# A change to a kernel

A Trainium2 kernel in raw Bass. Each change is traced through the code before it is run; then its result is given, and at the end why.

## The inputs

From the reference program:

~~~python
D_MODEL = 2048
BATCH = 1
SEQ = 512
DEPTH = 1
CHUNK = 64
N_PREV_CHUNKS = 8
BAND = N_PREV_CHUNKS + 1
REL_CLIP = 128
A_HEADS = 8
A_HEAD_DIM = 128
A_WIDTH = A_HEADS * A_HEAD_DIM
LRU_WIDTH = 512
LRU_BLOCKS = 8
LRU_BLOCK_DIM = LRU_WIDTH // LRU_BLOCKS
CONV_WIDTH = 4
LRU_C = 8.0
N_MEM = 256
C_HEADS = 4
C_HEAD_DIM = 128
C_WIDTH = C_HEADS * C_HEAD_DIM
MIX_WIDTH = A_WIDTH + LRU_WIDTH + C_WIDTH
IN_WIDTH = 3 * A_WIDTH + 2 * LRU_WIDTH + C_WIDTH
N_BRANCHES = 3
PEER_HEADS = 8
N_KEYS = 128
N_EXPERTS = N_KEYS * N_KEYS
PEER_QDIM = 256
PEER_HALF = PEER_QDIM // 2
PEER_TOPK = 16
TOK_BLOCK = 128
EPS = 1e-6
NEG = -1e30
kernel_name = "hybrid_chunk_attn_rglru_memxattn_peer"
~~~

The reference program's inputs, by name, type and shape:

~~~text
x: float32 [1, 512, 2048]
mem: float32 [1, 256, 2048]
norm1_g: float32 [2048]
w_in: float32 [2048, 4608]
attn_q_norm_g: float32 [128]
attn_k_norm_g: float32 [128]
rel_bias: float32 [8, 257]
conv_w: float32 [4, 512]
conv_b: float32 [512]
lru_wa: float32 [8, 64, 64]
lru_ba: float32 [512]
lru_wx: float32 [8, 64, 64]
lru_bx: float32 [512]
lru_lambda: float32 [512]
mem_norm_g: float32 [2048]
w_mem_kv: float32 [2048, 1024]
xq_norm_g: float32 [128]
xk_norm_g: float32 [128]
w_gate: float32 [2048, 6144]
b_gate: float32 [6144]
w_branch: float32 [2048, 2048]
w_o: float32 [2048, 2048]
norm2_g: float32 [2048]
w_peer_q: float32 [2048, 2048]
peer_keys: float32 [8, 2, 128, 128]
peer_u: float32 [16384, 2048]
peer_v: float32 [16384, 2048]
~~~

## The kernel

This version passes the check below. Parts that the changes do not touch are left out, as marked.

~~~python
from contextlib import ExitStack
import concourse.bass as bass
import numpy as np
from concourse import mybir
F32 = mybir.dt.float32
U32 = mybir.dt.uint32
F32R = mybir.dt.float32r
ALU = mybir.AluOpType
ACT = mybir.ActivationFunctionType
AX_X = mybir.AxisListType.X
P = 128
D = 2048
KC = D // P
S = 512
TT = S // P
MEM = 256
MT = MEM // P
CHUNK = 64
HA = 8
HC = 4
DH = 128
LC = 4
TAPS = 4
CLIP = 128
NREL = 2 * CLIP + 1
EXT = 3 * P
PH = 8
NKEYS = 128
TOPK = 16
JG = 8
NG = NKEYS // JG
ND = S - P
TG = TT - 1
TB = 32
NTB = ND // TB
HT = TB // 4
PAIRS = PH * TOPK
EPS = 1e-6
NEG = -1e30
LOWEST = -3.0e38
SCALE = float(DH) ** -0.5
SLOTS = 4
T_MK = 0
T_MV = T_MK + HC
T_QK = T_MV + 4
N_QK = 2 * HA + HC
T_LRU = T_QK + N_QK
T_V = T_LRU + 2 * LC
T_MIX = T_V + 8
T_WO = T_MIX + 4 * KC
T_PQ = T_WO + KC
S_LRU = T_LRU - T_QK
S_V = T_V - T_QK
S_MIX = T_MIX - T_QK
S_WO = S_MIX + 3 * KC
T_EXP = T_PQ + 2 * PH
class Steps:
    def __init__(self, eng, sem):
        self.eng, self.sem, self.start, self.n, self.turn, self.per = eng, sem, 0, 0, None, 0
    def loop(self, turn, per):
        self.start, self.n, self.turn, self.per = self.start + self.n, 0, turn, per
    def end(self, turns):
        assert self.n == self.per, (self.n, self.per)
        self.start, self.n, self.turn = self.start + turns * self.per, 0, None
    def did(self, ins):
        ins.then_inc(self.sem, 1)
        self.n += 1
        return self.n
    def wait(self, n=None):
        n = self.start + (self.n if n is None else n)
        self.eng.wait_ge(self.sem, n if self.turn is None else self.turn * self.per + n)
def hybrid_block(nc, x_t, mem_t, g1, g2, gmem, head_g, w_memk, w_memv, w_qk, w_lru_in, w_v, rel_rev,
                 lru_w, lru_vec, w_mix, b_gate, w_o, w_pq, keys, w_exp, u_rows, v_rows, out_t):
    ctx = ExitStack()
    with ctx:
        def sb(name, shape, dt=F32):
            return ctx.enter_context(nc.sbuf_tensor(name, shape, dt))
        def sem(name):
            return ctx.enter_context(nc.semaphore(name))
        ones = sb("ones", [P, P])
        ident = sb("ident", [P, P])
# ... lines 82 to 86 left out
        sp = sb("sp", [P, 6, LC])
        eps = sb("eps", [P, 1])
        rext = sb("rext", [HA, EXT])
        smax = sb("smax", [P, TT])
        nmax = sb("nmax", [P, TT])
        ssum = sb("ssum", [P, TT])
        rinv = sb("rinv", [P, TT])
        QM, KV, QC, GL, XL = 0, 4096, 12288, 14336, 16384
        MK, MV, TZ, Z = 18448, 19472, 20496, 22544
        base = -(-nc.sbuf_base // 64) * 64
        def place(name, kib, dims, dt=F32):
            return nc.alloc_sbuf_tensor_at(name, [P, *dims], dt, offset=base + int(kib * 1024))
# ... lines 99 to 126 left out
        def at(offset, *dims):
            n = int(np.prod(dims))
            v = arena[:, offset:offset + n]
            if len(dims) == 1:
                return v
            names = "abcd"[:len(dims)]
            return v.rearrange(f"p ({' '.join(names)}) -> p {' '.join(names)}", **dict(zip(names[1:], dims[1:])))
# ... lines 134 to 136 left out
        qT = at(QM, HA, S)
        kT = at(KV, HA, S)
        vA = at(KV + 4096, TT, HA * DH)
        qkc = at(QC, HC, S)
        gl = at(GL, LC, S)
        xl = at(XL, LC, S + TAPS - 1)
        mk = at(MK, HC, MEM)
        mv = at(MV, MT, HC * DH)
# ... lines 145 to 150 left out
        la = at(TZ + 1024, S)
        lr = at(TZ + 1536, S)
        tb = at(TZ, HA, 2 * P)
        s_sb = at(Z, TT, S)
        pT = [at(Z + 2048 + (0, 512, 896, 1152)[kt], (TT - kt) * P) for kt in range(TT)]
        pTc = [at(Z + 2048 + 512 * kt, S) for kt in range(MT)]
        qs = at(XL, S)
        vs = at(XL + 512, TT, DH)
        merged = at(KV, KC, S)
        sig = at(Z, 3, S)
        prod = at(Z + 1536, 3, S)
# ... lines 162 to 181 left out
        grec = at(MV + 64, TT * PH)
        routeT = at(XL, 3, ND)
        bank = [ctx.enter_context(nc.psum_tensor(f"bank{i}", [P, S], F32)) for i in range(8)]
        rel_dram = nc.dram_tensor("rel_ext", [P, HA, EXT], F32)
        table_dram = nc.dram_tensor("tables", [NTB, P, NKEYS * TB], F32).ap()
        slot_in = [sem(f"slot_in{i}") for i in range(SLOTS)]
        tile_done = sem("tile_done")
# ... lines 189 to 208 left out
            sem("rel_in"), sem("rel_filled"), sem("rel_out"), sem("bias_in"), sem("bias_ok"))
        class Attention:
            def __init__(self, n):
                self.staged = sem(f"{n}_staged")
                self.scores = sem(f"{n}_scores")
                self.taken = sem(f"{n}_taken")
                self.shifted = sem(f"{n}_shifted")
                self.exped = sem(f"{n}_exped")
                self.probs = sem(f"{n}_probs")
                self.turned = sem(f"{n}_turned")
                self.probsT = sem(f"{n}_probsT")
                self.mixed = sem(f"{n}_mixed")
                self.out = sem(f"{n}_out")
        at_a, at_c = Attention("band"), Attention("cross")
# ... lines 223 to 242 left out
        out_done = sem("out_done")
        wait_held, pool_held = sem("wait_held"), sem("pool_held")
        dve_step, pool_step = sem("dve_step"), sem("pool_step")
        def head_place(t, k):
            return arena[:, bass.ds((4 * t + k) * S + (t // 4) * (QC - 2 * HA * S), S)]
        def landed(eng, tile, turn=None, per=0):
            n = 16 * (tile // SLOTS + 1)
            eng.wait_ge(slot_in[tile % SLOTS], n if turn is None else turn * (16 * (per // SLOTS)) + n)
        block = ctx.enter_context(nc.Block())
        @block.sync
        def _(sync):
            def load(tile, src, turn=None, per=0):
                if tile >= SLOTS or turn is not None:
                    n = tile - SLOTS + 1
                    sync.wait_ge(tile_done, n if turn is None else turn * per + n)
                slot = ring[tile % SLOTS][:, :, :].rearrange("p a b -> p (a b)")
                sync.dma_start(slot, src).then_inc(slot_in[tile % SLOTS], 16)
            def row(w, n):
                return w[bass.ds(n, 1)].rearrange("a p n -> p (a n)")
            sync.dma_start(memT, mem_t).then_inc(mem_in, 16)
# ... lines 263 to 269 left out
            def load_half(slot, src):
                sync.dma_start(ring[slot][:, :, :].rearrange("p a b -> p (a b)"), src).then_inc(pair_in[slot], 16)
            for k in range(2):
                sync.wait_ge(tile_done, T_MV + k + 1)
                load_half(k, w_qk[k])
            def load_pairs(w, split, first, turns):
                with sync.Fori(0, turns) as t:
                    for k in range(2):
                        sync.wait_ge(quarter_lo, 8 * t + 4 * (split + k + 1))
                        load_half(k, row(w, 2 * t + first + k))
# ... lines 280 to 298 left out
            def load_raw(m, src):
                sync.wait_ge(split_lo, m - 1)
                sync.dma_start(ring[m_slot][:, :, :].rearrange("p a b -> p (a b)"), src).then_inc(raw_in[m_slot], 16)
# ... lines 302 to 327 left out
        def _(pool):
            nc.gpsimd.memset(ident[:, :], 0.0).then_inc(pool_step, 1)
            pool.iota(iota[:, :], [[1, P]], base=0, channel_multiplier=0,
                      allow_small_or_imprecise_dtypes=True).then_inc(const_made, 1)
            pool.wait_ge(pool_step, 1)
            pool.affine_select(out=ident[:, :], in_=ident[:, :], compare_op=ALU.not_equal, fill=1.0, base=0,
                               pattern=[[-1, P]], channel_multiplier=1).then_inc(const_made, 1)
            nc.gpsimd.memset(xl[:, :, 0:TAPS - 1], 0.0).then_inc(xl_zero, 1)
            nc.gpsimd.memset(lw, 0.0).then_inc(lw_zero, 1)
            def low_part(slot, number):
                for q in range(4):
                    part = slice(4 * q, 4 * q + 4)
                    pool.wait_ge(quarter_hi, 4 * number + q + 1)
                    nc.gpsimd.tensor_tensor(p_lo[:, part, :], ring[slot][:, part, :], p_hi[:, part, :].bitcast(F32),
                                            ALU.subtract).then_inc(quarter_lo, 1)
# ... lines 343 to 345 left out
            low_part(0, S_MIX)
            pool.wait_ge(lru_ok, LC)
            pool.wait_ge(head_ok, HC + N_QK)
            pool.wait_ge(v_copied, MT + 2 * TT)
            with pool.Fori(0, HA) as h:
                pool.wait_ge(at_a.mixed, h)
                nc.gpsimd.tensor_copy(qs, qT[:, bass.ds(h, 1), :].rearrange("p a s -> p (a s)")).then_inc(at_a.staged, 1)
                nc.gpsimd.tensor_copy(vs, vA[:, :, bass.ds(h * DH, DH)]).then_inc(at_a.staged, 1)
            with pool.Fori(0, HC) as h:
                pool.wait_ge(at_c.mixed, h)
                pool.wait_ge(at_a.mixed, HA)
                nc.gpsimd.tensor_copy(qs, qkc[:, bass.ds(h, 1), :].rearrange("p a s -> p (a s)")).then_inc(at_c.staged, 1)
                nc.gpsimd.tensor_copy(vs[:, 0:MT, :], mv[:, :, bass.ds(h * DH, DH)]).then_inc(at_c.staged, 1)
            with pool.Fori(0, KC) as c:
                for slot, k in ((1, 1), (0, 2), (0, 3)):
                    low_part(slot, 3 * c + S_MIX + k)
            pool.wait_ge(merged_ok, KC)
            nc.gpsimd.memset(sumsq, 0.0).then_inc(x2_sum, 1)
            def add_square(c):
                pool.wait_ge(x2_ok, c + 1)
                pool.wait_ge(x2_sum, c + 1)
                xk = xT[:, bass.ds(c, 1), :].rearrange("p a s -> p (a s)")
                nc.gpsimd.tensor_tensor(sqx, xk, xk, ALU.mult).then_inc(x2_sq, 1)
                pool.wait_ge(x2_sq, c + 1)
                nc.gpsimd.tensor_tensor(sumsq, sumsq, sqx, ALU.add).then_inc(x2_sum, 1)
            with pool.Fori(0, KC // 2 - 1) as t:
                for k in range(2):
# ... lines 373 to 377 left out
            with pool.Fori(0, PH) as t:
                for b in range(2):
                    pool.wait_ge(split_hi, 2 * t + b + 1)
                    nc.gpsimd.tensor_tensor(w_lo[b][:, :, :], ring[b][:, :, :], w_hi[b][:, :, :].bitcast(F32),
                                            ALU.subtract).then_inc(split_lo, 1)
            for number, rows in enumerate((u_rows, v_rows)):
                with pool.Fori(0, PAIRS // 2) as t:
                    for b in range(2):
                        pool.wait_ge(gath_free, 2 * t + b + 1 + number * PAIRS)
                        nc.gpsimd.tensor_copy(g_col[b][:, :], g_idx[:, bass.ds(2 * t + b, 1)]).then_inc(gath_col, 1)
                        pool.wait_ge(gath_col, 2 * t + b + 1 + number * PAIRS)
                        pool.sem_inc(pool_held, 1)
                        pool.indirect_dma_start(grow[b][:, :], None, rows, bass.IndirectOffsetOnAxis(g_col[b][:, :], 0)
                                                ).then_inc(gath_in[b], 16)
        @block.scalar
        def _(act_e):
            def f(out, in_, func=ACT.Copy, **kw):
                return nc.scalar.activation(out, in_, func, **kw)
# ... lines 396 to 412 left out
            def head_root(n, width, number):
                act_e.wait_ge(head_ss, number)
                f(rt[n % 2][:, 0:width], bank[4 + n % 2][:, 0:width], ACT.Sqrt, scale=1.0 / DH,
                  bias=eps[:, 0:1]).then_inc(head_rt, 1)
# ... lines 417 to 436 left out
            def high_part(slot, number, tiles, used, quarters=range(4)):
                act_e.wait_ge(pair_in[slot], 16 * tiles)
                for q in quarters:
                    if q < 3:
                        act_e.wait_ge(part_used, 3 * number + q - 2)
                    else:
                        act_e.wait_ge(tile_done, used)
                    part = slice(4 * q, 4 * q + 4)
                    f(p_hi[:, part, :], ring[slot][:, part, :]).then_inc(quarter_hi, 1)
# ... lines 446 to 462 left out
            def two_ahead(n):
                high_part(n % 2, n + 2 - T_QK, (n - T_QK) // 2 + 2, n + 2)
# ... lines 465 to 474 left out
            act_e.wait_ge(lam_abs, 1)
            f(sp[:, 1, :], sp[:, 0, :], ACT.Exp, scale=-1.0).then_inc(lam_exp, 1)
            for half in range(2):
                for n in range(3):
                    two_ahead(T_V + 4 * half + n)
                act_e.wait_ge(tile_done, T_V + 4 * half + 4)
                for m in range(TT):
                    f(vA[:, m, 512 * half:512 * half + 512], bank[4 * (1 - half) + m][:, :]).then_inc(v_copied, 1)
                if half == 0:
                    two_ahead(T_V + 3)
            act_e.wait_ge(conv_ok, LC)
            for side, dst in ((0, rg), (1, ig)):
                for k in range(LC):
                    act_e.wait_ge(lru_mm, LC * side + k + 1)
                    f(dst[:, k, :], bank[LC * side + k][:, :], ACT.Sigmoid,
                      bias=lvec[:, 5 + side, k:k + 1]).then_inc(lru_sig, 1)
            act_e.wait_ge(sp_ok, 1)
            act_e.wait_ge(lru_sig, LC)
            for k in range(LC):
                f(rg[:, k, :], rg[:, k, :], ACT.Tanh, scale=sp[:, 5, k:k + 1]).then_inc(lru_tanh, 1)
            for k in range(LC):
                act_e.wait_ge(lru_m2, k + 1)
                f(rg[:, k, :], rg[:, k, :], ACT.Sqrt).then_inc(lru_mult, 1)
            act_e.wait_ge(rel_filled, 1)
            act_e.dma_start(rel_dram.ap().rearrange("p h n -> h p n"),
                            rext[:, :].unsqueeze(1).to_broadcast([HA, P, EXT])).then_inc(rel_out, 16)
            act_e.wait_ge(rel_out, 16)
            act_e.wait_ge(lru_ok, LC)
            act_e.dma_start(tb, bass.AP(rel_dram, P - 1, [[HA * EXT - 1, P], [EXT, HA], [1, 2 * P]])).then_inc(bias_in, 16)
            def attention(a, turns, tiles, s_width, exp_in):
                with act_e.Fori(0, turns) as h:
                    for q in range(TT):
                        act_e.wait_ge(a.shifted, TT * h + q + 1)
                        w = s_width(q)
                        f(s_sb[:, q, 0:w], exp_in(q, w), ACT.Exp, bias=nmax[:, q:q + 1],
                          scale=1.0 if a is at_a else SCALE, accum_out=ssum[:, q:q + 1]).then_inc(a.exped, 1)
                    for kt in range(tiles):
                        act_e.wait_ge(a.turned, tiles * h + kt + 1)
                        act_e.wait_ge(a.mixed, h)
                        dst = pT[kt] if a is at_a else pTc[kt]
                        f(dst, bank[4 + kt][:, 0:dst.shape[-1]]).then_inc(a.probsT, 1)
            attention(at_a, HA, TT, lambda q: (q + 1) * P, lambda q, w: s_sb[:, q, 0:w])
            attention(at_c, HC, MT, lambda q: MEM, lambda q, w: bank[q][:, 0:w])
            with act_e.Fori(0, KC) as c:
                for b in range(3):
                    slot, tiles = ((1, 1), (0, 2), (0, 3))[b]
# ... lines 521 to 535 left out
            act_e.wait_ge(norm_ss, 3)
            f(rt2, bank[6][:, :], ACT.Sqrt, scale=1.0 / D, bias=eps[:, 0:1]).then_inc(norm_rt, 1)
            for c in range(KC):
                act_e.wait_ge(h2_made, c + 1)
                f(h_hi[:, c, :], h2[c % 2]).then_inc(h2_hi, 1)
            def high(n, b, free):
                act_e.wait_ge(raw_in[b], 16 * (n // 2) + 16)
                if free:
                    act_e.wait_ge(tile_done, n + T_PQ - 1)
                f(w_hi[b][:, :, :], ring[b][:, :, :]).then_inc(split_hi, 1)
# ... lines 546 to 548 left out
            def queries(t, last):
                for k in range(4):
                    act_e.wait_ge(tile_done, 4 * t + T_PQ + k + 1)
                    act_e.wait_ge(pq_scores, 4 * t)
                    f(qp[:, k, :], bank[k][:, :]).then_inc(pq_copied, 1)
                    if not (last and k >= 2):
                        high_in_turn(t, k)
                    act_e.wait_ge(pq_scores, 4 * t + k + 1)
                    act_e.wait_ge(sc_free, 4 * t + k + 1)
                    f(sc[:, k, :, :], bank[4 + k][:, :].rearrange("p (a b) -> p a b", a=TT)).then_inc(sc_copied, 1)
            def high_in_turn(t, k):
                b = k % 2
                act_e.wait_ge(raw_in[b], 32 * t + 16 * (k // 2 + 1) + 16)
                act_e.wait_ge(tile_done, 4 * t + T_PQ + k + 1)
                f(w_hi[b][:, :, :], ring[b][:, :, :]).then_inc(split_hi, 1)
# ... lines 564 to 586 left out
            def experts(g, last):
                for q in range(16):
                    act_e.wait_ge(tile_done, 16 * g + T_EXP + q + 1)
                    if q < JG:
                        act_e.wait_ge(act_ok, JG * g + max(q - 1, 0))
                        f(gel[q % 2][:, :], bank[q % 4][:, 0:ND], ACT.Gelu_apprx_tanh).then_inc(u_gelu, 1)
                    if not (last and q >= 14):
                        act_e.wait_ge(raw_in[q % 2], 128 * g + 16 * (PH + q // 2 + 1) + 16)
                        f(w_hi[q % 2][:, :, :], ring[q % 2][:, :, :]).then_inc(split_hi, 1)
# ... lines 596 to 603 left out
        def _(dve):
# ... lines 605 to 619 left out
            def head_norm(n, dst, width, gain, number):
                dve.wait_ge(head_rt, number)
                r = rt[n % 2][:, 0:width]
                st.did(v.reciprocal(r, r))
                st.wait()
                v.scalar_tensor_tensor(out=dst, in0=dst, scalar=gain, in1=r, op0=ALU.mult, op1=ALU.mult
                                       ).then_inc(head_ok, 1)
# ... lines 627 to 646 left out
            def step(ins):
                st.did(ins)
                st.wait()
# ... lines 650 to 692 left out
            dve.wait_ge(bias_in, 16)
            v.memset(tb[0:CHUNK, :, 2 * P - CHUNK:], NEG).then_inc(bias_ok, 1)
            dve.wait_ge(bias_ok, 1)
            def soften(a, h, q, w):
                dve.wait_ge(a.exped, TT * h + q + 1)
                st.did(v.reciprocal(rinv[:, q:q + 1], ssum[:, q:q + 1]))
                st.wait()
                v.tensor_scalar(s_sb[:, q, 0:w], s_sb[:, q, 0:w], rinv[:, q:q + 1], None, ALU.mult).then_inc(a.probs, 1)
            with dve.Fori(0, HA) as h:
                st.loop(h, 2 * TT + 2)
                dve.wait_ge(at_a.turned, TT * h)
                for q in range(TT):
                    dve.wait_ge(at_a.scores, TT * h + q + 1)
                    near = max(q - 1, 0) * P
                    w = (q + 1) * P
                    if near:
                        st.did(v.tensor_scalar(s_sb[:, q, 0:near], bank[q][:, 0:near], SCALE,
                                               tb[:, bass.ds(h, 1), 0:1].rearrange("p a b -> p (a b)"), ALU.mult, ALU.add))
                    v.scalar_tensor_tensor(
                        out=s_sb[:, q, near:w], in0=bank[q][:, near:w], scalar=SCALE,
                        in1=tb[:, bass.ds(h, 1), 2 * P - (w - near):].rearrange("p a b -> p (a b)"),
                        op0=ALU.mult, op1=ALU.add).then_inc(at_a.taken, 1)
                    st.wait()
                    dve.wait_ge(at_a.taken, TT * h + q + 1)
                    st.did(v.reduce_max(smax[:, q:q + 1], s_sb[:, q, 0:w], AX_X))
                    st.wait()
                    v.tensor_scalar(nmax[:, q:q + 1], smax[:, q:q + 1], -1.0, None, ALU.mult).then_inc(at_a.shifted, 1)
                    if q:
                        soften(at_a, h, q - 1, q * P)
                soften(at_a, h, TT - 1, S)
                dve.wait_ge(at_a.mixed, h + 1)
                dve.wait_ge(at_a.scores, TT * h + TT)
                v.tensor_scalar(qT[:, bass.ds(h, 1), :].rearrange("p a s -> p (a s)"), bank[0][:, :], 1.0, None,
                                ALU.mult).then_inc(at_a.out, 1)
                st.end(HA)
            with dve.Fori(0, HC) as h:
                st.loop(h, 2 * TT)
                dve.wait_ge(at_c.turned, MT * h)
                for q in range(TT):
                    dve.wait_ge(at_c.scores, TT * h + q + 1)
                    st.did(v.reduce_max(smax[:, q:q + 1], bank[q][:, 0:MEM], AX_X))
                    st.wait()
                    v.tensor_scalar(nmax[:, q:q + 1], smax[:, q:q + 1], -SCALE, None, ALU.mult).then_inc(at_c.shifted, 1)
                    if q:
                        soften(at_c, h, q - 1, MEM)
                soften(at_c, h, TT - 1, MEM)
                dve.wait_ge(at_c.mixed, h + 1)
                v.tensor_scalar(qkc[:, bass.ds(h, 1), :].rearrange("p a s -> p (a s)"), bank[0][:, :], 1.0, None,
                                ALU.mult).then_inc(at_c.out, 1)
                st.end(HC)
            with dve.Fori(0, KC) as c:
                st.loop(c, 1)
                dve.wait_ge(tile_done, 4 * c + T_MIX + 4)
# ... lines 746 to 749 left out
                st.did(v.tensor_tensor(prod[:, 0, :], prod[:, 0, :], prod[:, 1, :], ALU.add))
                st.wait()
                v.tensor_tensor(merged[:, bass.ds(c, 1), :].rearrange("p a s -> p (a s)"), prod[:, 0, :], prod[:, 2, :],
                                ALU.add).then_inc(merged_ok, 1)
# ... lines 754 to 776 left out
            dve.wait_ge(const_made, 4)
            v.tensor_copy(ident_r[:, :], ident[:, :]).then_inc(ident_ok, 1)
            dve.sem_inc(sc_free, 4)
            def best16(groups):
                def pause():
                    st.wait()
                    dve.sem_inc(wait_held, 1)
# ... lines 784 to 840 left out
            def one_hots(t, first):
                for q in range(4):
                    if not first or q >= 2:
                        dve.wait_ge(tab_mm, 8 * t + 2 * q - 2)
                    v.tensor_tensor(ohA[q % 2][:, :, :], iota[:, :].unsqueeze(1).to_broadcast([P, HT, P]),
                                    routeT[:, 0, bass.ds(TB * t + HT * q, HT)].unsqueeze(2).to_broadcast([P, HT, P]),
                                    ALU.is_equal).then_inc(oh_a, 1)
                    for n in range(HT):
                        tok = TB * t + HT * q + n
                        ins = v.tensor_scalar(ohB[q % 2][:, n, :], iota[:, :], routeT[:, 1, bass.ds(tok, 1)],
                                              routeT[:, 2, bass.ds(tok, 1)], ALU.is_equal, ALU.mult)
                    ins.then_inc(oh_b, 1)
# ... lines 853 to 855 left out
            def low(b, number):
                dve.wait_ge(split_hi, number)
                v.tensor_tensor(w_lo[b][:, :, :], ring[b][:, :, :], w_hi[b][:, :, :].bitcast(F32), ALU.subtract
                                ).then_inc(split_lo, 1)
# ... lines 860 to 862 left out
            def dot(g, q):
                dve.wait_ge(gath_in[q % 2], 128 * g + 16 * (q // 2) + 16)
                row = grow[q % 2][:, :].rearrange("p (a n) -> p a n", a=KC)
                v.scalar_tensor_tensor(out=row, in0=row, scalar=1.0, in1=h_tok, op0=ALU.mult, op1=ALU.mult,
                                       accum_out=g_dot[:, bass.ds(16 * g + q, 1)]).then_inc(gath_free, 1)
            def gather_add(g, q):
                dve.wait_ge(gath_in[q % 2], 128 * g + 16 * (q // 2) + 16)
                dve.wait_ge(gath_free, 16 * g + q + 2)
                row = grow[q % 2][:, :].rearrange("p (a n) -> p a n", a=KC)
                v.scalar_tensor_tensor(out=g_acc, in0=row, scalar=g_act[:, bass.ds(16 * g + q - PAIRS, 1)], in1=g_acc,
                                       op0=ALU.mult, op1=ALU.add).then_inc(gath_free, 1)
# ... lines 874 to 907 left out
        def _(pe):
            def mm(out, lhsT, rhs, start=True, stop=True):
                return nc.tensor.matmul(out, lhsT, rhs, start=start, stop=stop)
            def project(n, out, rhs, turn=None, per=0, ks=range(KC), inc=True):
                landed(pe, n, turn, per)
                for k in ks:
                    ins = mm(out, ring[n % SLOTS][:, k, :], rhs(k), start=(k == ks[0]), stop=(k == ks[-1]))
                if inc:
                    ins.then_inc(tile_done, 1)
            def head_sum(n, width, number):
                pe.wait_ge(head_sq, number)
                mm(bank[4 + n % 2][:, 0:width], ones[:, :], sq[n % 2][:, 0:width]).then_inc(head_ss, 1)
# ... lines 920 to 947 left out
            def split_mm(out, wh, wl, rh, rl, start, stop):
                mm(out, wh, rh, start=start, stop=False)
                mm(out, wh, rl, start=False, stop=False)
                return mm(out, wl, rh, start=False, stop=stop)
            def project_split(number, out, r_hi, r_lo, between=None):
                for q in range(4):
                    pe.wait_ge(quarter_lo, 4 * number + q + 1)
                    for c in range(4 * q, 4 * q + 4):
                        ins = split_mm(out, p_hi[:, c, :], p_lo[:, c, :], r_hi[:, c, :], r_lo[:, c, :], c == 0, c == KC - 1)
                    ins.then_inc(part_used if q < 3 else tile_done, 1)
                    if q == 0 and between is not None:
                        between()
# ... lines 960 to 962 left out
            def last_head(t, k):
                pe.wait_ge(head_rt, 4 * t + k + HC - 2)
                head_sum((k - 1) % 4, S, 4 * t + k + HC)
            def heads(t, first):
                for k in range(4):
                    if not first:
                        pe.wait_ge(head_sq, 4 * t + HC + k - 3)
                    project_split(4 * t + k, bank[k][:, :], norm_hi, norm_lo,
                                  None if first and k == 0 else lambda: last_head(t, k))
# ... lines 972 to 982 left out
            for half in range(2):
                if half:
                    pe.wait_ge(lin_copied, 2 * LC)
                for n in range(4):
                    wh, wl = (w[:, :, :].rearrange("p (c a) b -> p c (a b)", c=4) for w in (p_hi, p_lo))
                    for c in range(4):
                        pe.wait_ge(quarter_lo, 4 * (S_V + 4 * half + n) + c + 1)
                        for m in range(TT):
                            tok = slice(m * P, (m + 1) * P)
                            ins = split_mm(bank[4 * (1 - half) + m][:, :], norm_hi[:, 4 * n + c, tok], norm_lo[:, 4 * n + c, tok],
                                           wh[:, c, :], wl[:, c, :], n == 0 and c == 0, n == 3 and c == 3)
                        ins.then_inc(part_used if c < 3 else tile_done, 1)
            pe.wait_ge(lw_in, 64)
            pe.wait_ge(conv_ok, LC)
            pe.wait_ge(v_copied, MT + 2 * TT)
            for side in range(2):
                for k in range(LC):
                    mm(bank[LC * side + k][:, :], lw[:, side, k, :], xc[:, k, :]).then_inc(lru_mm, 1)
            pe.wait_ge(lru_sig, 2 * LC)
            with pe.Fori(0, HA) as h:
                pe.wait_ge(at_a.staged, 2 * h + 2)
                for q in range(TT):
                    pe.wait_ge(at_a.out, h)
                    mm(bank[q][:, 0:(q + 1) * P], qs[:, q * P:(q + 1) * P],
                       kT[:, bass.ds(h, 1), 0:(q + 1) * P].rearrange("p a s -> p (a s)")).then_inc(at_a.scores, 1)
                pe.wait_ge(at_a.probsT, TT * h)
                for q in range(TT):
                    pe.wait_ge(at_a.probs, TT * h + q + 1)
                    for kt in range(q + 1):
                        ins = nc.tensor.transpose(bank[4 + kt][:, (q - kt) * P:(q - kt + 1) * P],
                                                  s_sb[:, q, kt * P:(kt + 1) * P], ident[:, :])
                        if q == TT - 1:
                            ins.then_inc(at_a.turned, 1)
                for kt in range(TT):
                    pe.wait_ge(at_a.probsT, TT * h + kt + 1)
                    ins = mm(bank[0][:, kt * P:], vs[:, kt, :], pT[kt], start=(kt == 0), stop=(kt == TT - 1))
                ins.then_inc(at_a.mixed, 1)
            pe.wait_ge(at_a.out, HA)
            with pe.Fori(0, HC) as h:
                pe.wait_ge(at_c.staged, 2 * h + 2)
                pe.wait_ge(at_c.out, h)
                for q in range(TT):
                    mm(bank[q][:, 0:MEM], qs[:, q * P:(q + 1) * P],
                       mk[:, bass.ds(h, 1), :].rearrange("p a s -> p (a s)")).then_inc(at_c.scores, 1)
                pe.wait_ge(at_c.probsT, MT * h)
                for q in range(TT):
                    pe.wait_ge(at_c.probs, TT * h + q + 1)
                    for kt in range(MT):
                        ins = nc.tensor.transpose(bank[4 + kt][:, q * P:(q + 1) * P], s_sb[:, q, kt * P:(kt + 1) * P],
                                                  ident[:, :])
                        if q == TT - 1:
                            ins.then_inc(at_c.turned, 1)
                for kt in range(MT):
                    pe.wait_ge(at_c.probsT, MT * h + kt + 1)
                    ins = mm(bank[0][:, :], vs[:, kt, :], pTc[kt], start=(kt == 0), stop=(kt == MT - 1))
                ins.then_inc(at_c.mixed, 1)
            pe.wait_ge(at_c.out, HC)
            branch = ([qT[:, k, :] for k in range(HA)], [gl[:, k, :] for k in range(LC)], [qkc[:, k, :] for k in range(HC)])
            with pe.Fori(0, KC) as c:
# ... lines 1042 to 1057 left out
            pe.wait_ge(x2_sum, KC + 1)
            mm(bank[6][:, :], ones[:, :], sumsq).then_inc(norm_ss, 1)
            pe.wait_ge(keys_in, 16)
            def scores(n, k):
                pe.wait_ge(pq_copied, n + 1)
                for m in range(TT):
                    ins = mm(bank[4 + k][:, m * P:(m + 1) * P], qp[:, k, m * P:(m + 1) * P],
                             kys[:, bass.ds(n, 1), :].rearrange("p a n -> p (a n)"))
                ins.then_inc(pq_scores, 1)
# ... lines 1067 to 1099 left out
            def tables(t, first):
                for q in range(4):
                    pe.wait_ge(oh_a, 4 * t + q + 1)
                    pe.wait_ge(oh_b, 4 * t + q + 1)
                    for b in (2 * q, 2 * q + 1):
                        if not first:
                            pe.wait_ge(tab_copied, 8 * t + b - 7)
                        for n in range(4):
                            row = 4 * (b % 2) + n
                            ins = mm(bank[b][:, n * P:(n + 1) * P], ohA[q % 2][:, row, :], ohB[q % 2][:, row, :])
                        ins.then_inc(tab_mm, 1)
# ... lines 1111 to 1141 left out
def stationary(w):
    k, n = w.shape
    return np.ascontiguousarray(w.reshape(k // P, P, n // P, P).transpose(2, 1, 0, 3)).reshape(n // P, P, -1)
def moving(w):
    k, n = w.shape
    v = w.reshape(4, 4, P, n // 512, 512).transpose(3, 0, 2, 1, 4)
    return np.ascontiguousarray(v).reshape(-1, P, 2048)
def by_partition(vec):
    return np.ascontiguousarray(vec.reshape(-1, P).T)
# ... lines 1151 to 1157 left out
    mix = np.stack([*(stationary(a["w_gate"][:, b * D:(b + 1) * D]) for b in range(3)), stationary(a["w_branch"])], axis=1)
# ... lines 1159 to 1176 left out
def kernel(**inputs):
    import concourse.bacc as bacc
    from concourse.bass_utils import run_bass_kernel_spmd
    nc = bacc.Bacc("TRN2", target_bir_lowering=False, num_devices=1)
    arrays = {n: np.ascontiguousarray(v) for n, v in layout({n: np.asarray(v) for n, v in inputs.items()}).items()}
    args = [nc.dram_tensor(n, v.shape, mybir.dt.from_np(v.dtype), kind="ExternalInput").ap() for n, v in arrays.items()]
    out_t = nc.dram_tensor("out_t", (P, KC, S), F32, kind="ExternalOutput").ap()
    hybrid_block(nc, *args, out_t)
    r = run_bass_kernel_spmd(nc, [arrays], core_ids=[0])
    o = r.results[0]["out_t"]
    return np.ascontiguousarray(o.transpose(2, 1, 0).reshape(1, S, D))
~~~

## The check

Each version is built for the chip and then run in the instruction-level simulator with its race detector on. The run must end, and the outputs must be finite and agree with the reference within bounds. A version can fail by a data race, a semaphore race, a deadlock, NaN or inf, wrong values, a read of memory that it has not written, or a refusal by the build. The simulator fills memory that was never written with NaN and refuses most reads of bytes that still belong to an earlier tile.

## Change 1, to the kernel above

~~~diff
--- before.py
+++ after.py
@@ -87,10 +87,10 @@
         sp = sb("sp", [P, 6, LC])
         eps = sb("eps", [P, 1])
         rext = sb("rext", [HA, EXT])
-        smax = sb("smax", [P, TT])
-        nmax = sb("nmax", [P, TT])
-        ssum = sb("ssum", [P, TT])
-        rinv = sb("rinv", [P, TT])
+        smax = sb("smax", [P, 2, TT])
+        nmax = sb("nmax", [P, 2, TT])
+        ssum = sb("ssum", [P, 2, TT])
+        rinv = sb("rinv", [P, 2, TT])
         QM, KV, QC, GL, XL = 0, 4096, 12288, 14336, 16384
         MK, MV, TZ, Z = 18448, 19472, 20496, 22544
         base = -(-nc.sbuf_base // 64) * 64
@@ -151,11 +151,12 @@
         la = at(TZ + 1024, S)
         lr = at(TZ + 1536, S)
         tb = at(TZ, HA, 2 * P)
-        s_sb = at(Z, TT, S)
-        pT = [at(Z + 2048 + (0, 512, 896, 1152)[kt], (TT - kt) * P) for kt in range(TT)]
-        pTc = [at(Z + 2048 + 512 * kt, S) for kt in range(MT)]
-        qs = at(XL, S)
-        vs = at(XL + 512, TT, DH)
+        s_at = [P * q * (q + 1) // 2 for q in range(TT + 1)]
+        s_sb = [at(Z + s_at[TT] * e, s_at[TT]) for e in range(2)]
+        pT = [at(Z + 2 * s_at[TT] + (0, 512, 896, 1152)[kt], (TT - kt) * P) for kt in range(TT)]
+        pTc = [at(Z + 2 * s_at[TT] + 512 * kt, S) for kt in range(MT)]
+        qs = [at(XL + 512 * e, S) for e in range(2)]
+        vs = [at(XL + 1024 + 512 * e, TT, DH) for e in range(2)]
         merged = at(KV, KC, S)
         sig = at(Z, 3, S)
         prod = at(Z + 1536, 3, S)
@@ -182,6 +183,7 @@
         grec = at(MV + 64, TT * PH)
         routeT = at(XL, 3, ND)
         bank = [ctx.enter_context(nc.psum_tensor(f"bank{i}", [P, S], F32)) for i in range(8)]
+        t_ps = [bank[4][:, :], bank[5][:, 0:3 * P], bank[6][:, 0:2 * P], bank[5][:, 3 * P:]]
         rel_dram = nc.dram_tensor("rel_ext", [P, HA, EXT], F32)
         table_dram = nc.dram_tensor("tables", [NTB, P, NKEYS * TB], F32).ap()
         slot_in = [sem(f"slot_in{i}") for i in range(SLOTS)]
@@ -209,7 +211,8 @@
             sem("rel_in"), sem("rel_filled"), sem("rel_out"), sem("bias_in"), sem("bias_ok"))
         class Attention:
             def __init__(self, n):
-                self.staged = sem(f"{n}_staged")
+                self.staged_q = sem(f"{n}_staged_q")
+                self.staged_v = sem(f"{n}_staged_v")
                 self.scores = sem(f"{n}_scores")
                 self.taken = sem(f"{n}_taken")
                 self.shifted = sem(f"{n}_shifted")
@@ -243,8 +246,20 @@
         out_done = sem("out_done")
         wait_held, pool_held = sem("wait_held"), sem("pool_held")
         dve_step, pool_step = sem("dve_step"), sem("pool_step")
+        def band_s(e, q):
+            return s_sb[e][:, s_at[q]:s_at[q + 1]]
+        def cross_s(e, q):
+            return s_sb[e][:, MEM * q:MEM * (q + 1)]
         def head_place(t, k):
             return arena[:, bass.ds((4 * t + k) * S + (t // 4) * (QC - 2 * HA * S), S)]
+        def in_pairs(eng, heads, start, step):
+            for e in range(2):
+                start(e, e)
+            with eng.Fori(0, heads // 2 - 1) as t:
+                for e in range(2):
+                    step(2 * t + e, e, True)
+            for e in range(2):
+                step(heads - 2 + e, e, False)
         def landed(eng, tile, turn=None, per=0):
             n = 16 * (tile // SLOTS + 1)
             eng.wait_ge(slot_in[tile % SLOTS], n if turn is None else turn * (16 * (per // SLOTS)) + n)
@@ -347,15 +362,23 @@
             pool.wait_ge(lru_ok, LC)
             pool.wait_ge(head_ok, HC + N_QK)
             pool.wait_ge(v_copied, MT + 2 * TT)
-            with pool.Fori(0, HA) as h:
-                pool.wait_ge(at_a.mixed, h)
-                nc.gpsimd.tensor_copy(qs, qT[:, bass.ds(h, 1), :].rearrange("p a s -> p (a s)")).then_inc(at_a.staged, 1)
-                nc.gpsimd.tensor_copy(vs, vA[:, :, bass.ds(h * DH, DH)]).then_inc(at_a.staged, 1)
-            with pool.Fori(0, HC) as h:
-                pool.wait_ge(at_c.mixed, h)
-                pool.wait_ge(at_a.mixed, HA)
-                nc.gpsimd.tensor_copy(qs, qkc[:, bass.ds(h, 1), :].rearrange("p a s -> p (a s)")).then_inc(at_c.staged, 1)
-                nc.gpsimd.tensor_copy(vs[:, 0:MT, :], mv[:, :, bass.ds(h * DH, DH)]).then_inc(at_c.staged, 1)
+            def stage(a, heads, q_of, v_of, v_tiles):
+                def q_stage(h, e):
+                    nc.gpsimd.tensor_copy(qs[e], q_of[:, bass.ds(h, 1), :].rearrange("p a s -> p (a s)")).then_inc(a.staged_q, 1)
+                def v_stage(h, e):
+                    nc.gpsimd.tensor_copy(vs[e][:, 0:v_tiles, :], v_of[:, :, bass.ds(h * DH, DH)]).then_inc(a.staged_v, 1)
+                for e in range(2):
+                    q_stage(e, e)
+                    v_stage(e, e)
+                with pool.Fori(0, heads // 2 - 1) as t:
+                    for e in range(2):
+                        pool.wait_ge(a.scores, TT * (2 * t + e + 1))
+                        q_stage(2 * t + e + 2, e)
+                        pool.wait_ge(a.mixed, 2 * t + e + 1)
+                        v_stage(2 * t + e + 2, e)
+            stage(at_a, HA, qT, vA, TT)
+            pool.wait_ge(at_a.mixed, HA)
+            stage(at_c, HC, qkc, mv, MT)
             with pool.Fori(0, KC) as c:
                 for slot, k in ((1, 1), (0, 2), (0, 3)):
                     low_part(slot, 3 * c + S_MIX + k)
@@ -501,20 +524,22 @@
             act_e.wait_ge(rel_out, 16)
             act_e.wait_ge(lru_ok, LC)
             act_e.dma_start(tb, bass.AP(rel_dram, P - 1, [[HA * EXT - 1, P], [EXT, HA], [1, 2 * P]])).then_inc(bias_in, 16)
-            def attention(a, turns, tiles, s_width, exp_in):
-                with act_e.Fori(0, turns) as h:
+            def attention(a, heads, tiles, s_of, exp_in, turned_ps, dst, scale):
+                def exps(h, e):
                     for q in range(TT):
                         act_e.wait_ge(a.shifted, TT * h + q + 1)
-                        w = s_width(q)
-                        f(s_sb[:, q, 0:w], exp_in(q, w), ACT.Exp, bias=nmax[:, q:q + 1],
-                          scale=1.0 if a is at_a else SCALE, accum_out=ssum[:, q:q + 1]).then_inc(a.exped, 1)
+                        f(s_of(e, q), exp_in(e, q), ACT.Exp, bias=nmax[:, e, q:q + 1], scale=scale,
+                          accum_out=ssum[:, e, q:q + 1]).then_inc(a.exped, 1)
+                def copies(h, e, more):
+                    act_e.wait_ge(a.mixed, h)
                     for kt in range(tiles):
-                        act_e.wait_ge(a.turned, tiles * h + kt + 1)
-                        act_e.wait_ge(a.mixed, h)
-                        dst = pT[kt] if a is at_a else pTc[kt]
-                        f(dst, bank[4 + kt][:, 0:dst.shape[-1]]).then_inc(a.probsT, 1)
-            attention(at_a, HA, TT, lambda q: (q + 1) * P, lambda q, w: s_sb[:, q, 0:w])
-            attention(at_c, HC, MT, lambda q: MEM, lambda q, w: bank[q][:, 0:w])
+                        act_e.wait_ge(a.turned, tiles * h + (tiles if kt else 1))
+                        f(dst[kt], turned_ps[kt]).then_inc(a.probsT, 1)
+                    if more:
+                        exps(h + 2, e)
+                in_pairs(act_e, heads, exps, copies)
+            attention(at_a, HA, TT, band_s, band_s, t_ps, pT, 1.0)
+            attention(at_c, HC, MT, cross_s, lambda e, q: bank[q][:, 0:MEM], [bank[4][:, :], bank[5][:, :]], pTc, SCALE)
             with act_e.Fori(0, KC) as c:
                 for b in range(3):
                     slot, tiles = ((1, 1), (0, 2), (0, 3))[b]
@@ -693,53 +718,56 @@
             dve.wait_ge(bias_in, 16)
             v.memset(tb[0:CHUNK, :, 2 * P - CHUNK:], NEG).then_inc(bias_ok, 1)
             dve.wait_ge(bias_ok, 1)
-            def soften(a, h, q, w):
-                dve.wait_ge(a.exped, TT * h + q + 1)
-                st.did(v.reciprocal(rinv[:, q:q + 1], ssum[:, q:q + 1]))
-                st.wait()
-                v.tensor_scalar(s_sb[:, q, 0:w], s_sb[:, q, 0:w], rinv[:, q:q + 1], None, ALU.mult).then_inc(a.probs, 1)
-            with dve.Fori(0, HA) as h:
-                st.loop(h, 2 * TT + 2)
-                dve.wait_ge(at_a.turned, TT * h)
+            def attention(a, heads, scores, s_of, dst, steps):
+                def step(h, e, more):
+                    for q in range(TT):
+                        dve.wait_ge(a.exped, TT * h + q + 1)
+                        st.did(v.reciprocal(rinv[:, e, q:q + 1], ssum[:, e, q:q + 1]))
+                        st.wait()
+                        v.tensor_scalar(s_of(e, q), s_of(e, q), rinv[:, e, q:q + 1], None, ALU.mult).then_inc(a.probs, 1)
+                    if more:
+                        scores(h + 2, e)
+                    dve.wait_ge(a.mixed, h + 1)
+                    v.tensor_scalar(dst[:, bass.ds(h, 1), :].rearrange("p a s -> p (a s)"), bank[7][:, :], 1.0, None,
+                                    ALU.mult).then_inc(a.out, 1)
+                for e in range(2):
+                    scores(e, e)
+                with dve.Fori(0, heads // 2 - 1) as t:
+                    st.loop(t, 2 * (steps + TT))
+                    for e in range(2):
+                        step(2 * t + e, e, True)
+                    st.end(heads // 2 - 1)
+                for e in range(2):
+                    step(heads - 2 + e, e, False)
+            def band_scores(h, e):
+                if not isinstance(h, int):
+                    dve.wait_ge(at_a.turned, TT * (h - 1))
                 for q in range(TT):
                     dve.wait_ge(at_a.scores, TT * h + q + 1)
                     near = max(q - 1, 0) * P
                     w = (q + 1) * P
+                    row = band_s(e, q)
                     if near:
-                        st.did(v.tensor_scalar(s_sb[:, q, 0:near], bank[q][:, 0:near], SCALE,
+                        st.did(v.tensor_scalar(row[:, 0:near], bank[q][:, 0:near], SCALE,
                                                tb[:, bass.ds(h, 1), 0:1].rearrange("p a b -> p (a b)"), ALU.mult, ALU.add))
                     v.scalar_tensor_tensor(
-                        out=s_sb[:, q, near:w], in0=bank[q][:, near:w], scalar=SCALE,
+                        out=row[:, near:w], in0=bank[q][:, near:w], scalar=SCALE,
                         in1=tb[:, bass.ds(h, 1), 2 * P - (w - near):].rearrange("p a b -> p (a b)"),
                         op0=ALU.mult, op1=ALU.add).then_inc(at_a.taken, 1)
+                    if near:
+                        st.wait()
+                    dve.wait_ge(at_a.taken, TT * h + q + 1)
+                    st.did(v.reduce_max(smax[:, e, q:q + 1], row, AX_X))
                     st.wait()
-                    dve.wait_ge(at_a.taken, TT * h + q + 1)
-                    st.did(v.reduce_max(smax[:, q:q + 1], s_sb[:, q, 0:w], AX_X))
-                    st.wait()
-                    v.tensor_scalar(nmax[:, q:q + 1], smax[:, q:q + 1], -1.0, None, ALU.mult).then_inc(at_a.shifted, 1)
-                    if q:
-                        soften(at_a, h, q - 1, q * P)
-                soften(at_a, h, TT - 1, S)
-                dve.wait_ge(at_a.mixed, h + 1)
-                dve.wait_ge(at_a.scores, TT * h + TT)
-                v.tensor_scalar(qT[:, bass.ds(h, 1), :].rearrange("p a s -> p (a s)"), bank[0][:, :], 1.0, None,
-                                ALU.mult).then_inc(at_a.out, 1)
-                st.end(HA)
-            with dve.Fori(0, HC) as h:
-                st.loop(h, 2 * TT)
-                dve.wait_ge(at_c.turned, MT * h)
+                    v.tensor_scalar(nmax[:, e, q:q + 1], smax[:, e, q:q + 1], -1.0, None, ALU.mult).then_inc(at_a.shifted, 1)
+            def cross_scores(h, e):
                 for q in range(TT):
                     dve.wait_ge(at_c.scores, TT * h + q + 1)
-                    st.did(v.reduce_max(smax[:, q:q + 1], bank[q][:, 0:MEM], AX_X))
+                    st.did(v.reduce_max(smax[:, e, q:q + 1], bank[q][:, 0:MEM], AX_X))
                     st.wait()
-                    v.tensor_scalar(nmax[:, q:q + 1], smax[:, q:q + 1], -SCALE, None, ALU.mult).then_inc(at_c.shifted, 1)
-                    if q:
-                        soften(at_c, h, q - 1, MEM)
-                soften(at_c, h, TT - 1, MEM)
-                dve.wait_ge(at_c.mixed, h + 1)
-                v.tensor_scalar(qkc[:, bass.ds(h, 1), :].rearrange("p a s -> p (a s)"), bank[0][:, :], 1.0, None,
-                                ALU.mult).then_inc(at_c.out, 1)
-                st.end(HC)
+                    v.tensor_scalar(nmax[:, e, q:q + 1], smax[:, e, q:q + 1], -SCALE, None, ALU.mult).then_inc(at_c.shifted, 1)
+            attention(at_a, HA, band_scores, band_s, qT, TT + 2)
+            attention(at_c, HC, cross_scores, cross_s, qkc, TT)
             with dve.Fori(0, KC) as c:
                 st.loop(c, 1)
                 dve.wait_ge(tile_done, 4 * c + T_MIX + 4)
@@ -999,43 +1027,50 @@
                 for k in range(LC):
                     mm(bank[LC * side + k][:, :], lw[:, side, k, :], xc[:, k, :]).then_inc(lru_mm, 1)
             pe.wait_ge(lru_sig, 2 * LC)
-            with pe.Fori(0, HA) as h:
-                pe.wait_ge(at_a.staged, 2 * h + 2)
+            def band_scores(h, e):
+                pe.wait_ge(at_a.staged_q, h + 1)
+                pe.wait_ge(at_a.taken, TT * h)
                 for q in range(TT):
-                    pe.wait_ge(at_a.out, h)
-                    mm(bank[q][:, 0:(q + 1) * P], qs[:, q * P:(q + 1) * P],
+                    mm(bank[q][:, 0:(q + 1) * P], qs[e][:, q * P:(q + 1) * P],
                        kT[:, bass.ds(h, 1), 0:(q + 1) * P].rearrange("p a s -> p (a s)")).then_inc(at_a.scores, 1)
-                pe.wait_ge(at_a.probsT, TT * h)
+            def cross_scores(h, e):
+                pe.wait_ge(at_c.staged_q, h + 1)
+                pe.wait_ge(at_c.exped, TT * h)
                 for q in range(TT):
-                    pe.wait_ge(at_a.probs, TT * h + q + 1)
-                    for kt in range(q + 1):
-                        ins = nc.tensor.transpose(bank[4 + kt][:, (q - kt) * P:(q - kt + 1) * P],
-                                                  s_sb[:, q, kt * P:(kt + 1) * P], ident[:, :])
-                        if q == TT - 1:
-                            ins.then_inc(at_a.turned, 1)
-                for kt in range(TT):
-                    pe.wait_ge(at_a.probsT, TT * h + kt + 1)
-                    ins = mm(bank[0][:, kt * P:], vs[:, kt, :], pT[kt], start=(kt == 0), stop=(kt == TT - 1))
-                ins.then_inc(at_a.mixed, 1)
+                    mm(bank[q][:, 0:MEM], qs[e][:, q * P:(q + 1) * P],
+                       mk[:, bass.ds(h, 1), :].rearrange("p a s -> p (a s)")).then_inc(at_c.scores, 1)
+            def attention(a, heads, scores, turn, tiles, mix):
+                def step(h, e, more):
+                    pe.wait_ge(a.probsT, tiles * h)
+                    for q in range(TT):
+                        pe.wait_ge(a.probs, TT * h + q + 1)
+                        turn(e, q)
+                    if more:
+                        scores(h + 2, e)
+                    pe.wait_ge(a.staged_v, h + 1)
+                    pe.wait_ge(a.out, h)
+                    for kt in range(tiles):
+                        pe.wait_ge(a.probsT, tiles * h + kt + 1)
+                        ins = mix(e, kt)
+                    ins.then_inc(a.mixed, 1)
+                in_pairs(pe, heads, scores, step)
+            def band_turn(e, q):
+                for kt in range(q + 1):
+                    ins = nc.tensor.transpose(t_ps[kt][:, (q - kt) * P:(q - kt + 1) * P],
+                                              band_s(e, q)[:, kt * P:(kt + 1) * P], ident[:, :])
+                    if q == TT - 1:
+                        ins.then_inc(at_a.turned, 1)
+            def cross_turn(e, q):
+                for kt in range(MT):
+                    ins = nc.tensor.transpose(bank[4 + kt][:, q * P:(q + 1) * P], cross_s(e, q)[:, kt * P:(kt + 1) * P],
+                                              ident[:, :])
+                    if q == TT - 1:
+                        ins.then_inc(at_c.turned, 1)
+            attention(at_a, HA, band_scores, band_turn, TT,
+                      lambda e, kt: mm(bank[7][:, kt * P:], vs[e][:, kt, :], pT[kt], start=(kt == 0), stop=(kt == TT - 1)))
             pe.wait_ge(at_a.out, HA)
-            with pe.Fori(0, HC) as h:
-                pe.wait_ge(at_c.staged, 2 * h + 2)
-                pe.wait_ge(at_c.out, h)
-                for q in range(TT):
-                    mm(bank[q][:, 0:MEM], qs[:, q * P:(q + 1) * P],
-                       mk[:, bass.ds(h, 1), :].rearrange("p a s -> p (a s)")).then_inc(at_c.scores, 1)
-                pe.wait_ge(at_c.probsT, MT * h)
-                for q in range(TT):
-                    pe.wait_ge(at_c.probs, TT * h + q + 1)
-                    for kt in range(MT):
-                        ins = nc.tensor.transpose(bank[4 + kt][:, q * P:(q + 1) * P], s_sb[:, q, kt * P:(kt + 1) * P],
-                                                  ident[:, :])
-                        if q == TT - 1:
-                            ins.then_inc(at_c.turned, 1)
-                for kt in range(MT):
-                    pe.wait_ge(at_c.probsT, MT * h + kt + 1)
-                    ins = mm(bank[0][:, :], vs[:, kt, :], pTc[kt], start=(kt == 0), stop=(kt == MT - 1))
-                ins.then_inc(at_c.mixed, 1)
+            attention(at_c, HC, cross_scores, cross_turn, MT,
+                      lambda e, kt: mm(bank[7][:, :], vs[e][:, kt, :], pTc[kt], start=(kt == 0), stop=(kt == MT - 1)))
             pe.wait_ge(at_c.out, HC)
             branch = ([qT[:, k, :] for k in range(HA)], [gl[:, k, :] for k in range(LC)], [qkc[:, k, :] for k in range(HC)])
             with pe.Fori(0, KC) as c:
~~~

### Trace

1. Hunks in order.
 - `smax/nmax/ssum/rinv` become `[P, 2, TT]`.
 - `s_sb` becomes two packed buffers of 1280 words. `pT/pTc` move to Z+2560. `qs`, `vs` are doubled from XL.
 - `t_ps` maps the turned tiles to banks 4, 5, 6, 5.
 - `staged` splits into `staged_q`, `staged_v`.
 - Helpers `band_s`, `cross_s`, `in_pairs` are added.
 - Pool, scalar, vector and tensor programs are rewritten. Two heads start first, head h+2 is scored inside step h, and the mix goes to bank 7.

2. Sizes. `s_at` is 0, 128, 384, 768, 1280. The two buffers cover Z..Z+2560. `pT` ends at Z+2560+1152+128 = Z+3840, `pTc` at Z+3584. `cross_s` ends at 1024 of 1280. `qs` and `vs` end at XL+2048 = 18432, below MK = 18448. The old end of `pT` was Z+3328. The arena's length and the other tenants of Z+3328..Z+3840 are in left-out lines. Growth of the small tensors is 64 bytes per partition, and a total cannot be formed.

3. Does anyone still need the XL words from 1024 up? The pool stages only after `pool.wait_ge(lru_ok, LC)`, and `xl` feeds the recurrence before that. The vector engine starts scoring after `bias_in`, itself issued after `lru_ok`. Closed for printed users.

4. PSUM shapes. `t_ps` widths 512, 384, 256, 128 equal `pT` widths. Tiles 1 and 3 share bank 5: could ACT read one while PE turns the other? Copies with kt above 0 wait `tiles * h + tiles`, so all final transposes are complete. Copy 0 waits one increment and reads bank 4 alone, while PE may be in banks 5 and 6. The next turn waits `probsT, tiles * h`. The bit clearing in bank 5 harms no sum, because transposes there only overwrite.

5. Bank 7: `start=(kt == 0)` covers all 512 columns, and later tiles add to columns kt*P onward. No other group opens in bank 7. Its next first matmul waits `a.out, h`, so DVE has read head h-1. Before head 0, `lru_sig, 2 * LC` shows banks 0..7 were read.

6. Banks 0..3, band. `band_scores(h)` on PE waits `taken, TT * h`. For h=0 this is 0, for h=1 it is 4, for h=7 it is 28. The near `tensor_scalar` for q=2,3 carries only `dve_step`; is its read covered by `taken`? It precedes the signalled instruction on the vector queue. The Trainium skill's PSUM page calls that queue strict FIFO, though its VectorE page says that the pipeline flush after an op is not a visibility fence. Only a read of PSUM is at stake, and it is consumed before the later instruction completes. `one_hots`, which also signals only its last `ins`, relies on the same order. Closed.

7. Cross banks 0..3. PE waits `exped, TT * h`. Each exp follows `shifted`, which follows `reduce_max`, so both readers are done. The first cross scores follow `at_a.out, HA`.

8. Removed `st.wait()` for q=0,1: the only writer of `row` there is the `scalar_tensor_tensor`, and `taken, TT * h + q + 1` closes it before `reduce_max`. For q=2,3 `if near: st.wait()` covers the near part.

9. Reuse of `s_sb[e]`. Band head h overwrites head h-2, whose transposes end at count TT*(h-1). That is exactly the wait when `h` is not an int: head 2 waits 4, head 7 waits 24. Heads 0 and 1 are ints with nothing prior. Cross head h+2 is written by ACT after `copies(h)` waited turned 2h+2. Cross heads 0 and 1 are written after ACT waited for band turned 32. Closed.

10. Statistics. `nmax[e]` of head h is rewritten in `scores(h+2)`, after DVE waited every `exped` of h. `ssum[e]` is rewritten by ACT only after `shifted` of h+2, behind the reciprocals of h and their `st.wait()`. `rinv[e]` is written and read on DVE with a wait between. The crossing from band 6,7 to cross 0,1 keeps the same order.

11. Staging. Pool trip i waits scores 4(i+1), writes `q_stage(i+2)`, waits mixed i+1, writes `v_stage(i+2)`. The buffers' readers are head i. Trips cover 2..7 for band and 2..3 for cross. `at_a.mixed, HA` stands before cross staging. The writes of `qT[h]` and `qkc[h]` by DVE come after `mixed, h+1`, which follows the pool's read through `staged_q`.

12. `pT`: ACT waits `a.mixed, h` before copies of h. For cross h=0 that is 0, yet `pTc` overlaps `pT`. The copy also waits `at_c.turned, 1`, issued by PE after all band mixes and `at_a.out, HA`. Closed.

13. Step counts. Band scores make 4 reductions + 2 near = 6 and softening 4, so two heads make 20 = 2*(TT+2+TT). Cross: 4+4, so 16 = 2*(4+4). Before the loop n is 12 or 8, folded into `start`. `end(3)` and `end(1)` match the trips. The assertion holds, and the peeled steps continue from the right base.

14. Deadlock, first trips. Pool stages 0,1 freely. PE scores 0, DVE takes 4, PE scores 1. ACT exps 0,1; DVE softens 0; PE turns 0 and scores 2, which needs staged_q 3 (pool has scores 4) and taken 8, already given. DVE scores 2 needs turned 4. ACT copies 0 with mixed 0, then exps 2. PE mixes 0; DVE outputs 0; pool stages v2.

15. Middle trip h=3. PE turn needs probsT 12 and probs 16. Scores 5 need staged_q 6, which follows `v_stage(4)` and so needs mixed 3, already given in step 2. Mix needs out 3: DVE step 2 outputs after scoring 4, which PE issued in its own step 2. Last trip h=7: no scores; probsT 32, mixed 8, out 8. For cross, scores(h+2) needs exped 4(h+2); ACT did exps(h+1) before copies(h). No cycle.

16. Operands: pool touches only SBUF; each vector instruction has at most one PSUM tensor input; operands are fp32. Two more semaphores are made, against the 256 on the core, of which some are reserved; the total is partly in left-out lines. After attention, `at_c.out, HC` with the waited `probsT` frees the banks.

17. Weighing: no fault was found in the printed lines. The riskiest access is the reuse of `s_sb[e]` by head h+2, closed by `dve.wait_ge(at_a.turned, TT * (h - 1))`. What remains open is the unseen arena length and neighbours at Z+3328..Z+3840. The forecast is that it passes.

Verdict before the run: it passes the check (chance of passing: 85 in 100).

### Result

The version passed the check.

## Why change 1 passed

A near version failed with a data race:

~~~text
PsumBankConflict: PSUM bank conflict (core 0): DVE READ(bank1) and the earlier PE WRITE(bank1) both use PSUM bank 1, partitions 0-31, and nothing orders them: the earlier instruction is PE instruction #1891 and engine DVE is only synchronized with PE instructions through #1889.
Prior Instruction I-6694 :  PE Matmult out=[dt.float32@bank1_set:[[512, 128], [1, 384]]] in=[dt.float32@arena_55_set+4096:[[26640, 128], [1, 384]], dt.float32@arena_55_set+16640:[[26640, 128], [1, 128]]] start_tensor_calc=True stop_tensor_calc=True tile_size=(128, 128) tile_position=(0, 0)  update:S[band_scores]++1
[cut]
~~~

From that version to this one (the hunks that bear on the fault; 3 others are left out):

~~~diff
--- before.py
+++ after.py
@@ -184,7 +184,5 @@
         routeT = at(XL, 3, ND)
         bank = [ctx.enter_context(nc.psum_tensor(f"bank{i}", [P, S], F32)) for i in range(8)]
-        s_ps = [bank[1][:, 3 * P:], bank[2][:, 0:2 * P], bank[1][:, 0:3 * P], bank[0][:, :]]
         t_ps = [bank[4][:, :], bank[5][:, 0:3 * P], bank[6][:, 0:2 * P], bank[5][:, 3 * P:]]
-        c_ps = [[bank[2 * e + q // 2][:, (q % 2) * MEM:(q % 2 + 1) * MEM] for q in range(TT)] for e in range(2)]
         rel_dram = nc.dram_tensor("rel_ext", [P, HA, EXT], F32)
         table_dram = nc.dram_tensor("tables", [NTB, P, NKEYS * TB], F32).ap()
@@ -751,8 +749,8 @@
                     row = band_s(e, q)
                     if near:
-                        st.did(v.tensor_scalar(row[:, 0:near], s_ps[q][:, 0:near], SCALE,
+                        st.did(v.tensor_scalar(row[:, 0:near], bank[q][:, 0:near], SCALE,
                                                tb[:, bass.ds(h, 1), 0:1].rearrange("p a b -> p (a b)"), ALU.mult, ALU.add))
                     v.scalar_tensor_tensor(
-                        out=row[:, near:w], in0=s_ps[q][:, near:w], scalar=SCALE,
+                        out=row[:, near:w], in0=bank[q][:, near:w], scalar=SCALE,
                         in1=tb[:, bass.ds(h, 1), 2 * P - (w - near):].rearrange("p a b -> p (a b)"),
                         op0=ALU.mult, op1=ALU.add).then_inc(at_a.taken, 1)
@@ -1034,10 +1032,11 @@
                 pe.wait_ge(at_a.taken, TT * h)
                 for q in range(TT):
-                    mm(s_ps[q], qs[e][:, q * P:(q + 1) * P],
+                    mm(bank[q][:, 0:(q + 1) * P], qs[e][:, q * P:(q + 1) * P],
                        kT[:, bass.ds(h, 1), 0:(q + 1) * P].rearrange("p a s -> p (a s)")).then_inc(at_a.scores, 1)
             def cross_scores(h, e):
                 pe.wait_ge(at_c.staged_q, h + 1)
+                pe.wait_ge(at_c.exped, TT * h)
                 for q in range(TT):
-                    mm(c_ps[e][q], qs[e][:, q * P:(q + 1) * P],
+                    mm(bank[q][:, 0:MEM], qs[e][:, q * P:(q + 1) * P],
                        mk[:, bass.ds(h, 1), :].rearrange("p a s -> p (a s)")).then_inc(at_c.scores, 1)
             def attention(a, heads, scores, turn, tiles, mix):
~~~

The place where this most easily breaks is the band scores, where PE runs ahead of DVE inside one head. PE waits `at_a.taken, TT * h` once, then issues four matmuls. DVE starts on row q as soon as `at_a.scores, TT * h + q + 1` is met, while later rows are still being written. This is safe because `mm(bank[q][:, 0:(q + 1) * P]` gives each row its own bank, and the `taken` wait frees all four before the next head.

The near version put `s_ps[0]` at `bank[1][:, 3 * P:]` and `s_ps[2]` at `bank[1][:, 0:3 * P]`. Its message shows a PE write of 384 columns in bank 1. The operand at arena+16640 is XL + 256, which is `qs[0]` at q = 2, and arena+4096 is `kT` of head 0. DVE was synchronized only through #1889, against #1891. That fits #1889 as row 0 (likely), so the DVE read is likely row 0's.

The columns are disjoint, but the rule goes by bank and 32-partition quadrant. Both the message and the Trainium skill's PSUM page state it. By that page a chip would raise `PSUM_COLLISION` for such an overlap (not run).

The trace in hindsight. The forecast was right. One figure in step 13 is false: "Before the loop n is 12 or 8". Before the cross loop `n` is 16, since the two peeled band steps add 4 + 4 after `st.end` and the first two cross `scores` add 4 + 4. Before the band loop the scores add 12 to whatever earlier steps left in `n`. The conclusion stands, because `loop` folds all of `n` into `start`. 

What decided it was the set of reuse checks, steps 4 to 12, with the counts of 13 to 15. One real risk was left unstated: step 6 tests only the next head's rewrite ("0, for h=1 it is 4, for h=7 it is 28"). It never says that row q's read and the same head's later writes need different banks. Step 4 asked that question for bank 5 only.

Step 2 left the arena length open. The message's row of 26640 words covers Z+3840 = 26384 if the near version's arena is this one's. Steps 2 and 3 rest on left-out lines for the neighbours, and the pass settles them for the simulator. Step 6 leans partly on `one_hots`.

To carry over. When score tiles are packed into shared PSUM banks and the reader is released tile by tile, check each read against every later matmul that the writer may already have issued, by bank and quadrant and not by column.
